# A change to a kernel

A Trainium2 kernel in raw Bass. Each change is traced through the code before it is run; then its result is given, and at the end why.

## The inputs

From the reference program:

~~~python
D_MODEL = 1024
BATCH = 1
SEQ = 256
DEPTH = 2
CTX_LEN = 256
GRID_W = 64
N_HEADS = 8
N_KV_HEADS = 2
HEAD_DIM = 64
ATTN_W = N_HEADS * HEAD_DIM
KV_W = N_KV_HEADS * HEAD_DIM
CONV_W = D_MODEL - ATTN_W
MIX_W = ATTN_W + CONV_W
IN_W = ATTN_W + 2 * KV_W + 2 * CONV_W
CONV_K = 31
D_FF = 2816
N_EXPERTS = 8
TOP_K = 2
Q_BLOCK = 128
ROPE_THETA = 10000.0
EPS = 1e-6
kernel_name = "hybrid_attn_conformer_moe_prefix_dit"
_drawn_inputs = setup_inputs
def setup_inputs(seed: int = 0) -> dict:
    key = jax.random.key(seed)
    ks = jax.random.split(key, 32)
    f32 = jnp.float32
    n_dense = (DEPTH + 1) // 2
    n_moe = DEPTH // 2
    def nrm(k, shape, scale):
        return jax.random.normal(k, shape, f32) * scale
    return dict(
        x=nrm(ks[0], (BATCH, SEQ, D_MODEL), 1.0),
        c=nrm(ks[1], (BATCH, D_MODEL), 1.0),
        ctx=nrm(ks[2], (BATCH, CTX_LEN, D_MODEL), 1.0),
        c_ctx=nrm(ks[3], (D_MODEL,), 1.0),
        w_ada=nrm(ks[4], (DEPTH, D_MODEL, 6 * D_MODEL), D_MODEL ** -0.5),
        b_ada=nrm(ks[5], (DEPTH, 6 * D_MODEL), 0.01),
        norm1_g=1.0 + nrm(ks[6], (DEPTH, D_MODEL), 0.01),
        w_in=nrm(ks[7], (DEPTH, D_MODEL, IN_W), D_MODEL ** -0.5),
        q_norm_g=1.0 + nrm(ks[8], (DEPTH, HEAD_DIM), 0.01),
        k_norm_g=1.0 + nrm(ks[9], (DEPTH, HEAD_DIM), 0.01),
        dw_w=nrm(ks[10], (DEPTH, CONV_K, CONV_W), CONV_K ** -0.5),
        dw_b=nrm(ks[11], (DEPTH, CONV_W), 0.01),
        conv_ln_g=1.0 + nrm(ks[12], (DEPTH, CONV_W), 0.01),
        conv_ln_b=nrm(ks[13], (DEPTH, CONV_W), 0.01),
        w_out=nrm(ks[14], (DEPTH, MIX_W, D_MODEL), MIX_W ** -0.5),
        norm2_g=1.0 + nrm(ks[15], (DEPTH, D_MODEL), 0.01),
        ffn_w1=nrm(ks[16], (n_dense, D_MODEL, D_FF), D_MODEL ** -0.5),
        ffn_w3=nrm(ks[17], (n_dense, D_MODEL, D_FF), D_MODEL ** -0.5),
        ffn_w2=nrm(ks[18], (n_dense, D_FF, D_MODEL), D_FF ** -0.5),
        router_w=nrm(ks[19], (n_moe, D_MODEL, N_EXPERTS), D_MODEL ** -0.5),
        router_b=nrm(ks[20], (n_moe, N_EXPERTS), 0.01),
        exp_w1=nrm(ks[21], (n_moe, N_EXPERTS, D_MODEL, D_FF), D_MODEL ** -0.5),
        exp_w3=nrm(ks[22], (n_moe, N_EXPERTS, D_MODEL, D_FF), D_MODEL ** -0.5),
        exp_w2=nrm(ks[23], (n_moe, N_EXPERTS, D_FF, D_MODEL), D_FF ** -0.5),
        final_g=1.0 + nrm(ks[24], (D_MODEL,), 0.01),
    )
def setup_inputs(seed=0):
    import zlib
    import numpy as np
    out = dict(_drawn_inputs(seed))
    spreads = {}
    factors = {'norm1_g': 8.0,
     'q_norm_g': 8.0,
     'k_norm_g': 8.0,
     'dw_b': 8.0,
     'conv_ln_g': 4.259,
     'conv_ln_b': 5.171,
     'router_b': 30.343,
     'final_g': 32.361,
     'norm2_g': 3.202}
    for name, (base, spread) in spreads.items():
        noise = np.random.default_rng([zlib.crc32(name.encode()), seed]).standard_normal(out[name].shape)
        drawn = base * np.exp(spread * noise) if base else spread * noise
        out[name] = __import__('jax').numpy.asarray(drawn.astype(out[name].dtype))
    for name, factor in factors.items():
        out[name] = (out[name] * factor).astype(out[name].dtype)
    return out
~~~

## The kernel

This version passes the check below. Parts that the changes do not touch are left out, as marked.

~~~python
from contextlib import ExitStack
import concourse.bass as bass
from concourse import mybir
ALU = mybir.AluOpType
ACT = mybir.ActivationFunctionType
F32 = mybir.dt.float32
F32R = mybir.dt.float32r
AX = mybir.AxisListType.X
P = 128
D = 1024
KT = D // P
S = 256
TT = 2 * S
HD = 64
NQ = 512
NC = 4
INW = 1792
TAPS = 31
PAD = TAPS // 2
FF = 2816
NF = FF // P
NE = 8
EPS = 1e-6
BLOCK = 32
BLOCKS = 3
C = BLOCK * BLOCKS
ROUNDS = -(-S // C)
BIG = 1000.0
SLOTS = 5
SLOT = 2 * 3 * D
OFF = [s * SLOT for s in range(SLOTS)]
TAIL = OFF[4] + SLOT
RING = TAIL + 3 * D
MOE0 = 56
STAGE = SLOTS - 1
LN_MEAN = [[7, 8, 9, 10], [1, 1, 1, 1]]
LN_SUB = [12, 2]
LN_VAR = [15, 6]
TAPS_AT_UNIT = [[7, 8], [8, 9], [9, 9], [8, 9]]
TAPS_AT_HEAD = [10, 11, 8, 11, 7, 0]
TAPS_AT_PAIR = 6
IN_TILES = 14
V_TILE = 8
MOD_TURNS = [(0, 0), (0, 1), (0, 2), (1, 1), (1, 2), (1, 0)]
MOD_PIECES = [(l, b, n) for l, b in MOD_TURNS for n in ([0, 3, 1, 2] if (l, b) == (1, 0) else range(4))]
QK_ORDER = [4, 0, 1, 2, 3]
TILE_ORDER = [list(range(IN_TILES)), [0, 1, 2, 3, 8, 4, 5, 6, 7, 9, 10, 11, 12, 13]]
LAYER = IN_TILES + KT
DIAGONALS = [(0, k) for k in range(TAPS)] + [(1, k) for k in range(TAPS - 3, TAPS)]
UNIT_DONE_AT = [[2, 4, 6, 8], [2, 4, 7, 9]]
UNIT = 2048
RING_AT = [(3, 0), (3, 1), (3, 2), (4, 0), (4, 1), (4, 2), (2, 2), (2, 0), (2, 1), (0, 0), (0, 1), (0, 2),
           (1, 0), (1, 1), (1, 2), (5, 0)]
UNITS_HELD = len(RING_AT)
CH = 3
WIDTH = [1024, 1024, 768]
NG = NE * CH
ROW_UNITS = [w // 256 for w in WIDTH]
SMALL = [1, 3, 5, 7]
LARGE = [i for i in range(NE) if i not in SMALL]
RANK_OF_POSITION = [0] + [1 + (SMALL + LARGE[1:]).index(i) for i in range(1, NE)]
BLOCKS_OF = [2 if i in SMALL else BLOCKS for i in range(NE)]
BLOCK_ORDER = [[1, 0] if i in SMALL else [0, 1, 2] for i in range(NE)]
# ... lines 64 to 70 stand in the diff
SELECTS = len(GATHERS) + 1
def unit_at(v):
    s, third = RING_AT[v % UNITS_HELD]
    return OFF[0] + s * SLOT + third * UNIT
def unit_numbers():
    h, y, n = {}, {}, 0
    for g in range(NG + 1):
        if g < NG:
            for p in range(KT // 2):
                for m in range(2):
                    h[g, p, m] = n
                    n += 1
        if g:
            for u in range(ROW_UNITS[(g - 1) % CH]):
                y[g - 1, u] = n
                n += 1
    return h, y, n
H_UNIT, Y_UNIT, UNITS = unit_numbers()
def slots(i):
    return BLOCK * BLOCKS_OF[i]
def first_row(i):
    return sum(slots(p) for p in range(i))
def before(i, r, small, large):
    each = [small if p in SMALL else large for p in range(NE)]
    return r * sum(each) + sum(each[:i])
def before_group(g, r, small, large):
    return before(g // CH, r, CH * small, CH * large) + (g % CH) * (small if g // CH in SMALL else large)
CONSTS = ["ident", "mean_d", "mean_head", "mean_conv", "rot", "halves", "before", "ones"]
SEL = 8
FIRST = SEL + 2 * P
COS = SEL + len(CONSTS) * P
SIN = COS + S
IOTA = SIN + S
REV = IOTA + ROUNDS * C
KEY = REV + NE
RANK = KEY + NE
CAP = RANK + NE
LINE = CAP + NE
NCONST = LINE + NE
def backbone(nc, t, out):
    with ExitStack() as ctx:
        def sb(name, cols, rows=P):
            return ctx.enter_context(nc.sbuf_tensor(name, [rows, cols], F32))
        def sem(name):
            return ctx.enter_context(nc.semaphore(name))
        def view(name, cols, base, at):
            return nc.alloc_sbuf_tensor_at(name, [P, cols], F32R, offset=base + 4 * at)
        ring = sb("weight_ring", RING)
        ring_base = nc.sbuf_base - 4 * RING
        slot_r = [view(f"slot_halves_{i}", SLOT, ring_base, OFF[i]) for i in range(SLOTS)]
        tail_r = view("tail_halves", RING - TAIL, ring_base, TAIL)
        xT_base = nc.sbuf_base
        xT = sb("xT", KT * TT)
        hT_base = nc.sbuf_base
        hT = sb("hT", KT * TT)
        hT_r = view("hT_halves", KT * TT, hT_base, 0)
        scr_base = nc.sbuf_base
        scr = sb("scratch", 8192)
        scr_r = view("scratch_halves", 8192, scr_base, 0)
        con_base = nc.sbuf_base
        con = sb("constants", NCONST)
        vec1 = sb("vec1", 112)
        vec2 = sb("vec2", 60)
        dwt = sb("conv_weights", 248)
        rows = scr[:, 0:4 * P]
# ... lines 136 to 153 left out
        bank = [ctx.enter_context(nc.psum_tensor(f"bank{i}", [P, 512], F32)) for i in range(8)]
# ... lines 155 to 157 left out
        def const(name):
            i = SEL + CONSTS.index(name) * P
# ... lines 160 to 178 left out
        held = nc.alloc_sbuf_tensor_at("gathered", [P, 3 * 2048], F32, offset=xT_base + 4 * 2048)
# ... lines 180 to 196 left out
        def chunk_width(g):
            return WIDTH[g % CH] // 2
        def turned(g):
            return turned_at[g == NG - 1]
# ... lines 201 to 235 left out
        tok_mm, tok_ready, lg_mm, dm_ready, ed_ready, mask_ready, pos_mm, pos_ready = (
            sem(n) for n in ["tok_mm", "tok_ready", "lg_mm", "dm_ready", "ed_ready", "mask_ready",
# ... lines 238 to 240 left out
        sel_ready, gather_mm, gathered, row_mm, row_copied = (
            sem(n) for n in ["sel_ready", "gather_mm", "gathered", "row_mm", "row_copied"])
# ... lines 243 to 272 left out
        def ada(l, b, n, s):
            F[l]["ada"][b, n] = fill([(KT, 512, 0, k_major(t["w_ada"][l], 512 * (4 * b + n), 512 * (4 * b + n + 1)))],
                                     (mod_mm, MOD_PIECES.index((l, b, n)) + 1), s)
# ... lines 276 to 347 left out
               [tail_r[:, i * TT:(i + 1) * TT] for i in range(6)]
        def piece(h, halves=False):
            n, half = divmod(h, 2)
            return slot(F[0]["w13"][n // 2], KT, 256, half * KT * 256, halves)[:, :, (n % 2) * P:(n % 2 + 1) * P]
        def f2_row(n, halves=False):
            return slot(F[0]["w2"][n // 2], 2, D, 0, halves)[:, n % 2, :]
        def piece_count(h):
            return h + 1 if h < 4 else KT + h + 1
        def h_count(k):
            return 5 + k
        def second_count(n, a):
            return KT + 2 * NF + 2 * n + 1 + a
        def mixer_tile(g, halves=False):
            l, i = divmod(g, LAYER)
            if i >= IN_TILES:
                j = i - IN_TILES
                return slot(F[l]["wo"][j // 4], KT, 512, 0, halves)[:, :, j % 4 * P:(j % 4 + 1) * P]
            w = TILE_ORDER[l][i]
            if w < V_TILE:
                c, half = divmod(w, 2)
                u = slot(F[l]["u"][c // 2], 2 * KT, 256, 0, halves)
                return u[:, half * KT:(half + 1) * KT, c % 2 * P:(c % 2 + 1) * P]
            at = 640 if w == V_TILE else 128 * QK_ORDER[w - V_TILE - 1]
            return slot(F[l]["qkv"], KT, 768, 0, halves)[:, :, at:at + P]
        def mixer_hi(g):
            l, i = divmod(g, LAYER)
            if l == 0:
                if i < IN_TILES:
                    s_, at = [(0, 4096), (0, 5120), (2, 5120)][i % 3]
                else:
                    s_, at = [(0, 4096), (0, 5120), (2, 4096), (2, 5120)][(i - IN_TILES) % 4]
            elif i < IN_TILES:
                if i == 4:
                    s_, at = 1, 2048
                else:
                    s_, at = [(2, 4096), (2, 5120), (3, 4096), (3, 5120)][(i if i < 4 else i - 1) % 4]
            else:
                j = i - IN_TILES
                s_, at = [(2, 0), (2, 1024), (2, 2048), (2, 3072), (1, 4096), (1, 5120), (0, 4096), (0, 5120)][j]
            return slot_r[s_][:, at:at + KT * P].rearrange("p (k n) -> p k n", k=KT)
        def pairs(l):
            u = [(c, qt, 0, 0) for c in range(NC) for qt in range(2)]
            if l == 0:
                u += [(c, qt, 2, 1) for c in range(NC) for qt in range(2)]
            return u
        def query_column(pair):
            c, qt, _, sg = pair
            return 8 * c + 2 * (2 * sg + qt)
        def tap_order(l):
            if l == 0:
                order = [0] * 15 + [0, 1] * 15 + [1, 2] * 15 + [2, 3] * 15 + [3] * 15
            else:
                order = [1] * 20 + [1, 2] * 7 + [2] * 3 + [2, 3] * 20 + [3] * 10
            done, steps = [0] * NC, []
            before = {}
            for n, c in enumerate(order):
                steps.append((c, done[c] + 1, before.get(c)))
                before[c] = n + 1
                done[c] += 1
            assert done == ([0, TAPS - 4, TAPS - 1, TAPS - 1] if l else [TAPS - 1] * NC)
            return steps
        TAP_STEPS = [4 * (TAPS - 1), 3 * (TAPS - 1) - 3]
        DIAG_AT_TILE = 5
        DIAG_AT_HEAD = [4, 4, 3, 2, 1, 0, 0]
        segs = [[0, 1], [0]]
# ... lines 413 to 424 stand in the diff
            return r * sum(each) + sum(each[:i])
        pv = posm[:, 0:2 * NE].rearrange("p (e n) -> p e n", n=2)
        cv = comb[:, 0:2 * NE].rearrange("p (e n) -> p e n", n=2)
        placed, gate_last = (att[:, a:a + n].rearrange("p (e n) -> p e n", n=2) for a, n in ((16, 2 * NE), (32, 2)))
        of_position = scr[:, 7424:7488].rearrange("p (i e) -> p i e", e=NE)
        parts = scr[:, 7488:7616]
        key, rank, held_by, at_position, over, slots_by, line_by = (att[:, 40 + i * NE:48 + i * NE] for i in range(7))
        def rounds(eng, body, end):
            assert ROUNDS == 3
            body(0)
            eng.wait_ge(most_ready, 1)
            n = eng.value_load(most[0:1, 0:1], min_val=0, max_val=S)
            with eng.If(n > C):
                end(0, False)
                body(1)
                end(1, False)
                body(2)
                end(2, True)
            with eng.Else():
                end(0, True)
        block = ctx.enter_context(nc.Block())
        @block.sync
        def _(sp):
            sp.dma_start(xtok[:, 0:2, :], t["x"][0].rearrange("(n p) d -> p n d", p=P)).then_inc(x_in, 16)
            sp.dma_start(xtok[:, 2:4, :], t["ctx"][0].rearrange("(n p) d -> p n d", p=P)).then_inc(ctx_in, 16)
            for n, (parts, free) in enumerate(fills):
                if n >= SLOTS:
                    sp.wait_ge(*freed[n])
                for dst, src in parts:
                    sp.dma_start(dst, src).then_inc(filled[slot_of[n]], 16)
                if n == F[0]["qkv"]:
                    sp.dma_start(con[:, FIRST:], t["constants"][:, FIRST:]).then_inc(rest_in, 16)
                if n == F[0]["wo"][1]:
                    sp.dma_start(rw[:, :].rearrange("p (k e) -> p k e", k=KT),
                                 t["router_w"][0].rearrange("(k p) e -> p k e", p=P)).then_inc(vec_in, 16)
                    sp.dma_start(rb[:, :], t["router_b"][0:1, :].to_broadcast([P, NE])).then_inc(vec_in, 16)
            def load(v, dst, src):
                if v >= UNITS_HELD:
                    sp.wait_ge(unit_done, v - UNITS_HELD + 1)
                elif v < 7:
                    sp.wait_ge(mx_mm, 2 * IN_TILES)
                else:
                    sp.wait_ge(L[1]["wo_mm"], 4 if v < 11 else KT)
                sp.dma_start(dst, src).then_inc(unit_in[v % UNITS_HELD], 16)
            def expert_weights(r):
                expert = {}
                def of_expert(name, e):
                    return t[name][0, e] if e == 0 else t[name][0, bass.ds(expert[e], 1)].rearrange("a k n -> (a k) n")
                def first(g):
                    e, j = divmod(g, CH)
                    w = WIDTH[j]
                    if e and j == 0:
                        sp.wait_ge(most_ready, 1)
                        expert[e] = sp.value_load(expert_at[0:1, e:e + 1], min_val=0, max_val=NE - 1)
                    for p in range(KT // 2):
                        for m, name in enumerate(["exp_w3", "exp_w1"]):
                            v = UNITS * r + H_UNIT[g, p, m]
                            load(v, unit(v, w), of_expert(name, e).rearrange("(k p) n -> p k n", p=P)[
                                :, 2 * p:2 * p + 2, j * 1024:j * 1024 + w])
                def second(g):
                    e, j = divmod(g, CH)
                    for u in range(ROW_UNITS[j]):
                        v = UNITS * r + Y_UNIT[g, u]
                        f0 = j * 1024 + u * 256
                        load(v, unit(v, D), of_expert("exp_w2", e)[f0:f0 + 256, :].rearrange("(q p) n -> p q n", p=P))
                for g in range(NG):
# ... lines 491 to 493 left out
                second(NG - 1)
# ... lines 495 to 504 left out
        def _(pe):
# ... lines 506 to 545 left out
            def modulate(l, b, n):
                turn = MOD_TURNS.index((l, b))
                if n == 0:
                    pe.wait_ge(mod_row, turn + 3)
# ... lines 550 to 556 left out
            def turn_modulation(l, b):
                turn = MOD_TURNS.index((l, b))
                pe.wait_ge(mod_row, turn + 4)
                pe.wait_ge(mod_done, turn)
                for n in range(4):
                    i = pe.transpose(bank[7][:, n * P:(n + 1) * P], mrow[turn % 2][:, n * P:(n + 1) * P], ident)
# ... lines 563 to 918 left out
            def landed_unit(v):
                pe.wait_ge(unit_in[v % UNITS_HELD], unit_base[v % UNITS_HELD] + 16 * (v // UNITS_HELD + 1))
            def gather(r, turn, i_, ps):
                pe.wait_ge(sel_ready, SELECTS * r + turn + 1)
                cols = C * len(GATHERS[turn])
                for c in range(FILL_ROWS[turn]):
                    k = FILL_ROWS[turn] * i_ + c
                    if r + turn == 0:
                        pe.wait_ge(tok_ready, 2 if k < KT // 2 else 4)
                    for n in range(2):
                        i = mm(ps[:, c * cols:(c + 1) * cols], h2_rows[:, n, k * P:(k + 1) * P], sel_at[turn][n],
                               start=(n == 0), stop=(n == 1))
                i.then_inc(gather_mm, 1)
            def residual_rows(pr):
                half, n = divmod(pr, 2)
                for c in range(4):
                    i = pe.transpose(bank[ROW_BANK[pr + 1]][:, c * P:(c + 1) * P], xv[:, 4 * half + c, n * P:(n + 1) * P], ident)
                i.then_inc(row_mm, 1)
            def gate_rows():
                for half in range(2):
                    for c in range(4):
                        i = mm(bank[ROW_BANK[0]][HD * half:HD * half + HD, c * P:(c + 1) * P],
                               mods[1][:, 40 + 4 * half + c, 0:1].to_broadcast([P, HD]), ident, start=True, stop=True)
                i.then_inc(row_mm, 1)
            def slots_of_tokens(r, ps):
                pe.wait_ge(sel_ready, SELECTS * (r + 1))
                for n in range(2):
                    i = pe.transpose(ps[:, n * P:(n + 1) * P], sel_last[n], ident)
                i.then_inc(gather_mm, 1)
            def scatter(n):
                for half in range(2):
                    part = slice(HD * half, HD * half + HD)
                    mm(bank[SCATTER_BANK[2 * n + half]][:, :], to_token[part, n, :], rows_01[part, :],
                       start=True, stop=True).then_inc(scatter_mm, 1)
            def second_unit(r, g, u):
                e, j = divmod(g, CH)
                cw = chunk_width(g)
                at01, at2 = turned(g)
                v = UNITS * r + Y_UNIT[g, u]
                w2 = unit(v, D)
                if u == 0:
                    pe.wait_ge(a_t01, NG * r + g + 1)
                    if e not in SMALL:
                        pe.wait_ge(a_t2, before_group(g, r, 0, 1) + 1)
                    if j == 0 and NE * r + e:
                        pe.wait_ge(yt_ready, before(e, r, 1, 2))
                landed_unit(v)
                first, last = j == 0 and u == 0, j == CH - 1 and u == ROW_UNITS[j] - 1
                def at(tile):
                    return divmod(tile, cw // P)
                for i_ in range(2):
                    a, q = at(2 * u + i_)
                    for half in range(2):
                        for b in range(2):
                            c0 = q * P + b * HD + a * BLOCK
                            quarter = slice((2 * half + b) * BLOCK, (2 * half + b + 1) * BLOCK)
                            i = mm(bank[6][quarter, :], at01[:, c0:c0 + BLOCK], w2[:, i_, half * 512:(half + 1) * 512],
                                   start=(first and i_ == 0), stop=(last and i_ == 1))
                    if i_ == 0 and e not in SMALL:
                        for half in range(2):
                            for i2 in range(2):
                                a2, q2 = at(2 * u + i2)
                                c0 = q2 * HD + a2 * BLOCK
                                quarter = slice((2 * half + i2) * BLOCK, (2 * half + i2 + 1) * BLOCK)
# ... lines 983 to 989 stand in the diff
                    pe.wait_ge(a_tok, before_group(g, r, 2, 3) + 2)
                    for q in range(nq):
                        i = pe.transpose(s01[:, q * P:(q + 1) * P], act_01[:, q * P:(q + 1) * P], ident)
                    i.then_inc(a_mm, 1)
                    if g // CH not in SMALL:
                        pe.wait_ge(a_tok, before_group(g, r, 2, 3) + 3)
                        for q in range(nq):
                            i = pe.transpose(s2[:, q * HD:(q + 1) * HD], act_2[:, q * P:(q + 1) * P], ident[0:HD, 0:HD])
                        i.then_inc(a_mm, 1)
                def pair(g, p):
                    e = g // CH
                    cw = chunk_width(g)
                    v3, v1 = UNITS * r + H_UNIT[g, p, 0], UNITS * r + H_UNIT[g, p, 1]
                    w3, w1 = unit(v3, 2 * cw), unit(v1, 2 * cw)
                    landed_unit(v3)
                    landed_unit(v1)
                    for kk in range(2):
                        k = 2 * p + kk
                        for b in BLOCK_ORDER[e]:
                            ps = sums(g, b)
                            last = b == BLOCK_ORDER[e][-1]
                            for job in range(4):
                                w = w1 if (job < 2) == (b == 1) else w3
                                a = job % 2
                                i = mm(ps[BLOCK * job:BLOCK * (job + 1), 0:cw], gathered_block(e, k, b),
                                       w[:, kk, a * cw:(a + 1) * cw], start=(k == 0), stop=(k == KT - 1))
                                if kk == 1 and last and a == 1:
# ... lines 1017 to 1030 stand in the diff
                    if g == 1 and r == 0:
                        pe.wait_ge(pos_ready, 2)
                    if g == ROW_STEP + 1 and r == 0:
                        pe.wait_ge(row_copied, 5)
                    if g == NG - 1:
                        pe.wait_ge(gathered, FILLS * (r + 1))
# ... lines 1037 to 1043 stand in the diff
                            if p == 0:
                                pe.wait_ge(L[1]["x1"], KT)
# ... lines 1046 to 1052 stand in the diff
                            if p >= 2:
                                pe.wait_ge(gathered, fill_of(turn_, k - 1, r))
                            gather(r, turn_, k, fill_sums(g, p))
                        if g == NG - 2 and p == 2:
                            slots_of_tokens(r, sums(g - 1, 2))
                    if g:
                        for u in range(ROW_UNITS[(g - 1) % CH]):
# ... lines 1060 to 1066 stand in the diff
                for n in range(2):
                    scatter(n)
            rounds(pe, experts, last_scatter)
        @block.gpsimd
        def _(pool):
            def rows_fetched(r):
                pool.wait_ge(row_index, r + 1)
                pool.wait_ge(row_kept, kept_before(NE - 1, r))
                for i in range(4):
                    pool.indirect_dma_start(chosen[i], None, rows_kept[:, :],
                                            bass.IndirectOffsetOnAxis(ap=row_at[:, i:i + 1], axis=0)
                                            ).then_inc(row_back, 16)
            rounds(pool, rows_fetched, lambda r, last: None)
        @block.scalar
        def _(act):
            act.dma_start(con[:, 0:FIRST], t["constants"][:, 0:FIRST]).then_inc(const_in, 16)
            act.dma_start(crows[0:8, :], t["c"].rearrange("b (a p) -> (b a) p", p=P)).then_inc(c_in, 16)
            act.dma_start(crows[8:16, :], t["c_ctx"].rearrange("(a p) -> a p", p=P)).then_inc(c_in, 16)
            act.dma_start(rows[0:48, 0:P], t["b_ada"][0].rearrange("(a p) -> a p", p=P)).then_inc(rows_in, 16)
            act.dma_start(rows[48:96, 0:P], t["b_ada"][1].rearrange("(a p) -> a p", p=P)).then_inc(rows_in, 16)
            at = 0
            for name, n in [("norm1_g", 16), ("norm2_g", 16), ("dw_b", 8), ("conv_ln_g", 8), ("conv_ln_b", 8)]:
                act.dma_start(rows[at:at + n, P:2 * P],
                              t[name].rearrange("l (a p) -> (l a) p", p=P)).then_inc(rows_in, 16)
                at += n
            for i, name in enumerate(["q_norm_g", "k_norm_g"]):
                for h in range(2):
                    act.dma_start(rows[at + 2 * i:at + 2 * i + 2, P + h * HD:P + (h + 1) * HD],
                                  t[name]).then_inc(rows_in, 16)
            for l in range(2):
                act.dma_start(rows[0:TAPS * NC, (2 + l) * P:(3 + l) * P],
                              t["dw_w"][l].rearrange("k (a p) -> (k a) p", p=P)).then_inc(rows_in, 16)
            f = act.activation
            def root_table(i):
                f(spare[0:1, i:i + 1], eps[0:1, 0:1], ACT.Sqrt)
            def norm_root(number, T, done, ps=bank[4]):
                act.wait_ge(norm_mm, number)
                f(rstd[0:T // 4, 0:P], ps[0:T // 4, 0:P], ACT.Sqrt, bias=eps[0:T // 4, 0:1]).then_inc(done, 1)
            def root(dst, bank_, T, stat, n, done):
                act.wait_ge(stat, n)
                f(dst[:, 0:T], bank_[:, 0:T], ACT.Sqrt, bias=eps[:, 0:1]).then_inc(done, 1)
            act.wait_ge(eps_ready, 1)
            act.wait_ge(vec_ready, 1)
            for v in range(2):
                f(silu_cv[:, :, v], vec1[:, 96 + 8 * v:104 + 8 * v], ACT.Silu).then_inc(silu_ready, 1)
            root_table(0)
            for c in range(0, KT, 2):
                act.wait_ge(xt_mm, c + 1)
                f(xv[:, c, :], bank[c][:, :], ACT.Copy).then_inc(xt_even, 1)
            def first_rows(n):
                act.wait_ge(mod_mm, n + 1)
                f(mrow0[n], bank[[2, 3, 6, 0][n]][:, :], ACT.Copy).then_inc(mod_row, 1)
            def modulation_rows(l, b):
                turn = MOD_TURNS.index((l, b))
                act.wait_ge(mod_mm, 4 * turn + 4)
                if turn >= 3:
                    act.wait_ge(mod_t, turn - 1)
                f(mrow[turn % 2], bank[6][:, :], ACT.Copy).then_inc(mod_row, 1)
            def mixer_halves(l, i):
                if l == 0 and i < IN_TILES:
                    if i >= 3:
                        act.wait_ge(mx_mm, i - 2)
                elif l == 0:
                    act.wait_ge(mx_mm, IN_TILES)
                    act.wait_ge(mod_t, 5)
# ... lines 1132 to 1384 left out
                        act.wait_ge(f_mm, 2 * n + 1)
                        f(aT[n], bank[n % 2][:, :], ACT.Silu).then_inc(f_silu, 1)
                        if 0 < n < NF - 1:
                            piece_halves(2 * n + 2)
                            piece_halves(2 * n + 3)
                    for n in range(2, NF):
                        second_halves(n)
                        if n in (19, 20):
                            mixer_halves(1, 2 * n - 38)
                            mixer_halves(1, 2 * n - 37)
                        if n == 21:
                            mixer_halves(1, 4)
            act.wait_ge(lg_mm, 1)
            f(lgT[1], bank[4][32:32 + NE, 0:P], ACT.Copy).then_inc(lg_ready, 1)
            for b in range(4):
                act.wait_ge(tok_mm, b + 1)
                f(h2_rows[:, b % 2, (b // 2) * 512:(b // 2 + 1) * 512], bank[b][:, :], ACT.Copy).then_inc(tok_ready, 1)
            act.wait_ge(dm_ready, 1)
            f(rt[:, 122:124], rt[:, 120:122], ACT.Exp).then_inc(ed_ready, 1)
            def rows_kept_of(e, r):
                if r:
                    act.wait_ge(row_back, 64 * r)
                for z, (rows_, b, n) in enumerate([(rows_01, 0, HD), (rows_2, 2, BLOCK)][:BLOCKS_OF[e] - 1]):
                    act.wait_ge(yt_ready, before(e, r, 1, 2) + z + 1)
                    for half in range(2):
                        at = first_row(e) + b * BLOCK
                        act.dma_start(rows_kept[at:at + n, half * 512:(half + 1) * 512],
                                      rows_[HD * half:HD * half + n, :]).then_inc(row_kept, 16)
            def experts(r):
                def gathered_rows(turn, i_, ps):
                    act.wait_ge(gather_mm, fill_of(turn, i_ + 1, r))
                    m, ks = len(GATHERS[turn]), FILL_ROWS[turn]
                    at = PLACE[GATHERS[turn][0]] * KT * C
                    to = held[:, at:at + m * KT * C].rearrange("p (b k t) -> p k b t", b=m, k=KT)
                    f(to[:, ks * i_:ks * i_ + ks, :, :], ps[:, 0:ks * m * C].rearrange("p (k b t) -> p k b t", k=ks, b=m),
                      ACT.Copy).then_inc(gathered, 1)
                def gated(g):
                    cw = chunk_width(g)
                    e = g // CH
                    act.wait_ge(a_mm, before_group(g, r, 1, 2))
                    for n, b in enumerate(BLOCK_ORDER[e]):
                        if n < BLOCKS_OF[e] - 1:
                            act.wait_ge(h_done, before_group(g, r, 1, 2) + n + 1)
                        else:
                            act.wait_ge(unit_done, UNITS * r + H_UNIT[g, KT // 2 - 1, 1] + 1)
                        part = slice(0, HD) if b == 1 else slice(HD, P)
                        f(act_rows(b)[:, 0:cw], sums(g, b)[part, 0:cw], ACT.Silu).then_inc(a_silu, 1)
                def first_turned(g):
                    cw = chunk_width(g)
                    act.wait_ge(a_mm, before_group(g, r, 1, 2) + 1)
                    f(turned(g)[0][:, 0:cw], sums(g, 0)[:, 0:cw], ACT.Copy).then_inc(a_t01, 1)
                def rows_shifted(e):
                    act.wait_ge(unit_done, UNITS * r + Y_UNIT[CH * e + CH - 1, ROW_UNITS[CH - 1] - 1] + 1)
                    if (NE - 1) * r + e:
                        act.wait_ge(row_kept, kept_before(e, r))
                    for half in range(2):
                        f(rows_2[HD * half:HD * half + BLOCK, :],
                          bank[7][HD * half + BLOCK:HD * half + HD, :], ACT.Copy).then_inc(y_shift, 1)
                if r:
                    act.wait_ge(row_added, 4 * r)
                    act.wait_ge(scatter_mm, 4 * r)
                for i_ in range(4):
                    gathered_rows(0, i_, bank[FIRST_FILL_BANK[i_]])
                for g in range(NG):
# ... lines 1449 to 1456 stand in the diff
                        for turn_, k in fills_at(g, p):
                            gathered_rows(turn_, k, fill_sums(g, p))
                    if g == NG - 2:
# ... lines 1460 to 1465 stand in the diff
                    act.wait_ge(gather_mm, FILLS * (r + 1))
                    act.dma_start(final_b, t["final_g"].rearrange("(a d) -> a d", a=1).to_broadcast([P, D])
                                  ).then_inc(final_in, 16)
                    root_table(4 + r)
                    act.wait_ge(row_added, 4 * (r + 1))
                    for i_ in range(4):
                        n, half = divmod(i_, 2)
                        act.wait_ge(scatter_added, 4 * r + i_ + 1)
                        f(hT[:, i_ * 512:(i_ + 1) * 512], ftok[:, n, half, :], ACT.Square,
                          accum_out=att[:, 2 * n + half:2 * n + half + 1]).then_inc(sqf, 1)
                    for n in range(2):
                        act.wait_ge(sumf, n + 1)
                        f(att[:, 6 + n:7 + n], att[:, 4 + n:5 + n], ACT.Sqrt, bias=eps[:, 0:1],
                          scale=1 / D).then_inc(rootf, 1)
            rounds(act, experts, last_rows)
        @block.vector
        def _(dve):
            chain = [0]
            def link(ins):
                chain[0] += 1
                ins.then_inc(dve_chain, 1)
                dve.wait_ge(dve_chain, chain[0])
            ts, tt, stt = dve.tensor_scalar, dve.tensor_tensor, dve.scalar_tensor_tensor
            link(dve.memset(silu_c[:, :], 0.0))
            dve.memset(eps[:, :], EPS).then_inc(eps_ready, 1)
            dve.wait_ge(vec_mm, 1)
            dve.tensor_copy(vec1[:, 96:112], bank[7][:, 0:16]).then_inc(vec_ready, 1)
            for c in range(1, KT, 2):
                dve.wait_ge(xt_mm, c + 1)
                dve.tensor_copy(xv[:, c, :], bank[c][:, :]).then_inc(xt_odd, 1)
            dve.memset(ypad[:, :, :, 0:PAD], 0.0)
            link(dve.memset(ypad[:, :, :, PAD + S:], 0.0))
            def norm_invert(number, T):
                dve.reciprocal(rstd[0:T // 4, 0:P], rstd[0:T // 4, 0:P]).then_inc(norm_inv, 1)
                dve.wait_ge(norm_spread, number)
            def scale(c, T, done):
                tt(hv[:, c, 0:T], xv[:, c, 0:T], bank[5][:, 0:T], ALU.mult).then_inc(done, 1)
            def residual(ps, l, c, gate, sg, done):
                x = xv[:, c, sg * S:(sg + 1) * S]
                stt(out=x, in0=ps[:, sg * S:(sg + 1) * S], scalar=mods[l][:, gate + c, sg:sg + 1],
                    in1=x, op0=ALU.mult, op1=ALU.add).then_inc(done, 1)
            def mixer_rest(l, i):
                g = LAYER * l + i
                dve.wait_ge(mx_hi, g + 1)
                tt(mixer_tile(g, True), mixer_tile(g), mixer_hi(g).bitcast(F32), ALU.subtract).then_inc(mx_lo, 1)
            def x_rest(l, k):
                dve.wait_ge(hx_hi, 2 * KT * l + k + 1)
                T = S if l and k >= KT else TT
                hi = (x_hi if k < KT else mix_hi)[l][k % KT]
                tt(x_lo[k % KT][:, 0:T], hv[:, k % KT, 0:T], hi.bitcast(F32), ALU.subtract).then_inc(hx_lo, 1)
            def piece_rest(h):
                dve.wait_ge(hi_ready, piece_count(h))
                tt(piece(h, True), piece(h), piece_head(h).bitcast(F32), ALU.subtract).then_inc(lo_ready, 1)
            def second_rest(n):
                dve.wait_ge(hi_ready, second_count(n, 0))
                tt(f2_row(n, True), f2_row(n), f2_hi[n % 2].bitcast(F32), ALU.subtract).then_inc(lo_ready, 1)
                dve.wait_ge(hi_ready, second_count(n, 1))
                tt(a_lo[n], aT[n], a_hi[n % 2].bitcast(F32), ALU.subtract).then_inc(lo_ready, 1)
            def modulation(l, b):
                turn = MOD_TURNS.index((l, b))
                dve.wait_ge(mod_t, turn + 1)
                lo = 16 * b
                bias = vec1[:, l * 48 + lo:l * 48 + lo + 16].rearrange("p (m v) -> p m v", v=1).to_broadcast([P, 16, 2])
                ps = bank[7][:, :].rearrange("p (m q) -> p m q", q=32)[:, :, 0:2]
# ... lines 1530 to 1538 left out
                dve.wait_ge(mod_done, turn + 1)
# ... lines 1540 to 1855 left out
            def rows_scaled(e, r):
                dve.wait_ge(unit_done, UNITS * r + Y_UNIT[CH * e + CH - 1, ROW_UNITS[CH - 1] - 1] + 1)
# ... lines 1858 to 1914 left out
            def experts(r):
# ... lines 1916 to 1918 left out
                def select(turn):
                    if turn < 2 and r:
                        dve.wait_ge(gather_mm, fill_of(3, KT, r - 1))
                    elif turn == 2:
                        dve.wait_ge(gather_mm, fill_of(1, 4, r))
                        if r == 0:
                            dve.wait_ge(row_mm, 5)
                    elif turn == 3:
                        dve.wait_ge(gather_mm, fill_of(2, 4, r))
                    for n in range(2):
                        to = sel_at[turn][n]
                        for i_, e in enumerate(GATHERS[turn]):
                            at = (placed if turn else pv)[:, e, n:n + 1]
# ... lines 1932 to 1941 left out
                def gated(g):
                    cw = chunk_width(g)
                    for n, b in enumerate(BLOCK_ORDER[g // CH]):
# ... lines 1945 to 1952 left out
                def rows_copied():
                    dve.wait_ge(row_mm, 1)
                    dve.tensor_copy(gate_b, bank[ROW_BANK[0]][:, :]).then_inc(row_copied, 1)
                    for pr in range(4):
                        half, n = divmod(pr, 2)
                        dve.wait_ge(row_mm, pr + 2)
                        dve.tensor_copy(ftok[:, n, half, :], bank[ROW_BANK[pr + 1]][:, :]).then_inc(row_copied, 1)
# ... lines 1960 to 1967 left out
                for g in range(NG):
                    e, j = divmod(g, CH)
                    if e and j == 1:
                        rows_scaled(e - 1, r)
                    if g and (g - 1) // CH not in SMALL:
# ... lines 1973 to 1983 left out
                    elif g == NG - 1:
# ... lines 1985 to 2013 left out
            rounds(dve, experts, last_rows)
# ... lines 2015 to 2059 left out
~~~

## The check

Each version is built for the chip and then run in the instruction-level simulator with its race detector on. The run must end, and the outputs must be finite and agree with the reference within bounds. A version can fail by a data race, a semaphore race, a deadlock, NaN or inf, wrong values, a read of memory that it has not written, or a refusal by the build. The simulator fills memory that was never written with NaN and refuses most reads of bytes that still belong to an earlier tile. The race detector takes semaphore waits and drains, with what follows from them, as order. Queue order serves between TensorE's matmuls and transposes, except in the row-tile case below; on another engine it does not order a compute instruction's write after an earlier compute instruction's read, whatever the distance. It also counts as data races, when nothing orders them, two engines on one PSUM bank and 32-partition quadrant, reads included; two matmuls from different row tiles of one tiling mode into one bank and quadrant; and two Pool instructions in which different Q7 cores both read or both write the same 16 partitions, the cores being counted from each operand's start partition. A wait on an engine's compute instruction covers its earlier compute instructions. Most reads of SBUF or PSUM bytes last written under another tensor's name are refused, padding included.

## Change 1, to the kernel above

~~~diff
--- before.py
+++ after.py
@@ -64,7 +64,7 @@
 PLACE = [3, 4, 5, 6, 1, 2, 3, 0]
 GATHERS = [(0,), (1,), (2, 3), (7, 4, 5, 6)]
 FILL_ROWS = [2, 2, 2, 1]
-FILL_STEPS = [None, [(1, 0), (1, 1), (2, 0), (2, 1)], [(4, 0), (4, 1), (5, 0), (5, 1)],
+FILL_STEPS = [None, None, [(4, 0), (4, 1), (5, 0), (5, 1)],
               [(g, p) for g in (10, 11) for p in range(4)]]
 FIRST_FILL = [0, 4, 8, 12]
 FILLS = 21
@@ -413,12 +413,13 @@
         def fill_of(turn, i, r):
             return FILLS * r + FIRST_FILL[turn] + i
         def fills_at(g, spot):
-            return [(turn, FILL_STEPS[turn].index((g, spot))) for turn in (1, 2, 3) if (g, spot) in FILL_STEPS[turn]]
+            return [(turn, FILL_STEPS[turn].index((g, spot))) for turn in (2, 3) if (g, spot) in FILL_STEPS[turn]]
         def fill_sums(g, spot):
             return sums(g - 1, 2 - spot % 2)
         FIRST_FILL_BANK = [7, 6, 5, 3]
         ROW_STEP = CH
-        ROW_BANK = [5, 2, 5, 2, 5]
+        ROW_BANK = [2, 2, 2, 2, 5]
+        NEXT_FILL_BANK = 5
         SCATTER_BANK = [0, 1, 2, 5]
         def kept_before(i, r):
             each = [32 if p in SMALL else 64 for p in range(NE - 1)]
@@ -983,7 +984,7 @@
                                 mm(bank[7][quarter, :], at2[:, c0:c0 + BLOCK], w2[:, i2, half * 512:(half + 1) * 512],
                                    start=first, stop=last)
                 i.then_inc(unit_done, 1)
-            def experts(r):
+            def expert_steps(r, begin, end):
                 def turn(g):
                     s01, s2 = sums(g, 0), sums(g, 1)
                     nq = chunk_width(g) // P
@@ -1017,14 +1018,17 @@
                                     i.then_inc(unit_done, 1)
                             if k == KT - 1 and not last:
                                 i.then_inc(h_done, 1)
-                if r:
+                if r and begin == 0:
                     pe.wait_ge(yt_ready, before(0, r, 1, 2))
                     pe.wait_ge(scatter_added, 4 * r)
-                for i_ in range(4):
-                    gather(r, 0, i_, bank[FIRST_FILL_BANK[i_]])
-                for g in range(NG):
+                if begin == 0:
+                    gather(r, 0, 0, bank[FIRST_FILL_BANK[0]])
+                    gather(r, 0, 1, bank[FIRST_FILL_BANK[1]])
+                    if r == 0:
+                        pe.wait_ge(tok_ready, 4)
+                for g in range(begin, end):
                     e, j = divmod(g, CH)
-                    for turn_ in (1, 2, 3):
+                    for turn_ in (2, 3):
                         if g in [step + 1 for step, _ in FILL_STEPS[turn_]]:
                             done = [step < g for step, _ in FILL_STEPS[turn_]].count(True)
                             pe.wait_ge(gathered, fill_of(turn_, done, r))
@@ -1037,7 +1041,15 @@
                     for p in range(KT // 2):
                         if g == 0:
                             pe.wait_ge(gathered, fill_of(0, p + 1, r))
+                        if g == CH:
+                            pe.wait_ge(gathered, fill_of(1, p + 1, r))
+                            if p < 3:
+                                gather(r, 1, p + 1, bank[NEXT_FILL_BANK])
                         pair(g, p)
+                        if g == CH - 1 and p == KT // 2 - 1:
+                            gather(r, 1, 0, bank[NEXT_FILL_BANK])
+                        if g == 0 and p < 2:
+                            gather(r, 0, p + 2, bank[FIRST_FILL_BANK[p + 2]])
                         if g and p == 0:
                             turn(g - 1)
                         if g == ROW_STEP and r == 0:
@@ -1046,7 +1058,9 @@
                                 gate_rows()
                             else:
                                 pe.wait_ge(row_copied, p)
-                            residual_rows(p)
+                                residual_rows(p - 1)
+                            if p == KT // 2 - 1:
+                                residual_rows(p)
                         for turn_, k in fills_at(g, p):
                             if p == 1 and (g - 1) // CH not in SMALL:
                                 pe.wait_ge(a_t2, before_group(g - 1, r, 0, 1) + 1)
@@ -1060,7 +1074,10 @@
                             if g == NG - 1 and u == 2:
                                 turn(g)
                             second_unit(r, g - 1, u)
+            def experts(r):
+                expert_steps(r, 0, NG - 1)
             def last_scatter(r, last):
+                expert_steps(r, NG - 1, NG)
                 for u in range(ROW_UNITS[CH - 1]):
                     second_unit(r, NG - 1, u)
                 pe.wait_ge(yt_ready, before(0, r + 1, 1, 2))
@@ -1449,8 +1466,13 @@
                     e, j = divmod(g, CH)
                     if e and j == 1 and e - 1 not in SMALL:
                         rows_shifted(e - 1)
+                    if g == CH:
+                        gathered_rows(1, 1, bank[NEXT_FILL_BANK])
                     if g:
                         first_turned(g - 1)
+                    if g == CH:
+                        gathered_rows(1, 2, bank[NEXT_FILL_BANK])
+                        gathered_rows(1, 3, bank[NEXT_FILL_BANK])
                     if e and j == 1:
                         rows_kept_of(e - 1, r)
                     for p in range(KT // 2):
@@ -1460,6 +1482,8 @@
                         act.wait_ge(gather_mm, FILLS * (r + 1))
                         f(held[:, 4864:5120], sums(g - 1, 2)[:, 0:2 * P], ACT.Copy).then_inc(gathered, 1)
                     gated(g)
+                    if g == CH - 1:
+                        gathered_rows(1, 0, bank[NEXT_FILL_BANK])
                 first_turned(NG - 1)
             def last_rows(r, last):
                 if last:
~~~

### Trace

1. Hunks in order.
   - `FILL_STEPS[1]` becomes None.
   - `fills_at` covers turns 2 and 3 only.
   - `ROW_BANK` becomes [2,2,2,2,5], and `NEXT_FILL_BANK = 5` is new.
   - PE's `experts(r)` becomes `expert_steps(r, begin, end)`. Turn 0 issues two gathers before the loop and two inside g=0, with an added `tok_ready` wait.
   - Turn 1 gathers move to the end of g=2 and to g=3, in bank 5.
   - Residual rows move one spot later.
   - PE's g=23 moves into `last_scatter`.
   - ScalarE's copies of turn 1 move to g=2 and g=3.

2. Is None still indexed? The printed users are `fills_at` and PE's loop `for turn_ in (2, 3)`, both narrowed. `SELECTS` uses `GATHERS`. The fill counts are 4+4+4+8+1 = 21, still `FILLS`. No printed line touches the None.

3. Which banks does `sums` use? Its definition is left out. The printed code points to banks 0,1,2 for even g and 3,4,5 for odd g: the old rows at g=3 used bank 5 first, which small expert 1 leaves free, and then bank 2 after `turn(2)`. The following steps use this map.

4. Turn 0, r=0. PE gathers fill 0 to bank 7 and fill 1 to bank 6, reaching `gather_mm` 2, then waits `tok_ready` 4. Does pair(0,0) overwrite banks 0..2 while ScalarE still copies tokens out of them? The added wait closes that. At p=0 PE waits `gathered` 1, runs the pair with k=0,1, then gathers k=4,5 to bank 5. At p=1 it waits 2 and gathers k=6,7 to bank 3. At p=2 and p=3 it waits 3 and 4. ScalarE copies in order 7,6,5,3 and each copy needs only a gather already issued, so there is no cycle. At g=1 the pairs write banks 3 to 5 and bank 6 is used by `second_unit`; `gathered` 4 was awaited at g=0, p=3.

5. Turn 0, r=1. The `yt_ready` and `scatter_added` waits stand under `r and begin == 0`, ahead of the first gather. Bank 5, a scatter bank, is therefore read out before its gather.

6. Turn 1, first gather: after pair(2,3), into bank 5. Could readers of group 1's third block still be there? `turn(1)` ran at g=2, p=0 and waited `a_tok` at `before_group(1, r, 2, 3) + 3`, the third product of group 1. Its increment is in left-out VectorE lines, but `turn` uses it before transposing `act_2`, so it follows the product, which needs ScalarE's Silu. Both reads of bank 5 are behind it. `gather_mm` becomes 5.

7. ScalarE at g=2: `gated(2)` waits `a_mm` 4 (turns 0 and 1) and the end of pair(2,3), all issued earlier on PE. Then `gathered_rows(1, 0, ...)` raises `gathered` to 5. Meanwhile PE's `second_unit(r, 1, u)` needs `a_t01` 2, produced by `first_turned(1)` before `gated(2)`. This is acyclic.

8. g=3.
   - p=0: PE waits `gathered` 5, gathers fill 1 (`gather_mm` 6), runs the pair with k=0,1 and does `turn(2)`.
   - ScalarE copies fill 1 (`gathered` 6), then `first_turned(2)` waits `a_mm` 5, raised by `turn(2)`.
   - p=1: PE waits 6 and gathers fill 2, which ScalarE copies after `first_turned(2)`.
   - p=2: PE waits 7 and gathers fill 3. p=3: PE waits 8.
   
   Every rewrite of bank 5 follows the copy of the previous fill. PE never needs a ScalarE action queued behind a later gather.

9. Rows at g=3, r=0.
   - p=0: gate rows to bank 2 after `turn(2)`, whose `a_tok` +3 wait covers the third block of group 2.
   - p=1: waits `row_copied` 1, residual 0 to bank 2. p=2: waits 2, residual 1 to bank 2.
   - p=3: waits 3, residual 2 to bank 2, then residual 3 to bank 5.
   
   Is bank 5 free then? `gathered` 8 was awaited at the start of p=3. VectorE reads `ROW_BANK[pr + 1]` after `row_mm` `pr + 2`: 2,3,4 give bank 2 and 5 gives bank 5, matching. Group 4 waits `row_copied` 5, so fill 2,0 in bank 5 at g=4 and the bank 2 fill at g=5 are behind the copies.

10. Deadlock with VectorE's `select(2)`? It waits `gather_mm` 8 and, at r=0, `row_mm` 5. `row_mm` 5 needs `row_copied` 3, so the call must already stand after `rows_copied`; its place is left out. `gather_mm` 8 comes at p=2, before `row_mm` 5. At r=1 it needs PE's `turn(2)`, hence `gated(2)` on VectorE, which precedes the row spot.

11. Does later reading of `sel_at[1]` meet a writer? The printed writer `select(2)` waits `fill_of(1, 4, r)`, and `select(0/1)` of the next round waits turn 3's last gather. `rows_copied` writes `gate_b` and `ftok` from `row_mm` 1 on, which formerly covered all turn 1 gathers and now covers only two. Whether those tensors alias `sel_at[1]` is in left-out lines, a residual risk. Expert 1's destination is held columns 3072 to 3839, clear of `xv`, whose 4096 columns end at held 2047. Residual reads are unharmed.

12. Accumulation: each gather column range opens with `start=(n == 0)` and closes before the next range. Bank 5 has no open group, since expert 1 uses only blocks 1 and 0. The rows and gathers there use full row tiles, so no two row tiles meet in one bank.

13. The split at NG-1: g=0..22 in the body, g=23 in `end`, in both branches. Does PE's earlier `most_ready` wait block? SyncE already needs it for expert 1's weights at g=3, which PE consumes, so it is raised by then. SyncE and ScalarE issue group 23's loads and copies in their bodies independently, and PE supplies the increments in `end`. `turn(23)` is inside g=23 at u=2, and `last_scatter` itself uses only `second_unit`, which is defined outside. The r=1 and r=2 order is body, end, body, end, so every count is raised in the same order as before.

14. No certain fault is found. The riskiest new access is bank 5 shared by turn 1 fills and residual 3, closed by `pe.wait_ge(gathered, fill_of(1, p + 1, r))`. The remaining doubt is aliasing of `sel_at[1]` with the row copies, which would be a race. The forecast is a pass.

Verdict before the run: it passes the check (chance of passing: 83 in 100).

### Result

The version passed the check. It also gave the right result on a Trainium2 chip.

## Why change 1 passed

A near version failed with a data race:

~~~text
PsumBankConflict: PSUM bank conflict (core 0): DVE READ(bank2) and the earlier PE WRITE(bank2) both use PSUM bank 2, partitions 0-31, and nothing orders them: the earlier instruction is PE instruction #4516 and engine DVE is only synchronized with PE instructions through #4512.
Prior Instruction I-9151 :  PE Matmult out=[dt.float32@bank2_set+384:[[512, 128], [1, 128]]] in=[dt.float32@constants_set+8:[[1872, 128], [1, 128]], dt.float32@xT_set+1536:[[4096, 128], [1, 128]]] start_tensor_calc=True stop_tensor_calc=True is_transpose=True tile_size=(128, 128) tile_position=(0, 0)  update:S[row_mm]++1
[cut]
~~~

From that version to this one:

~~~diff
--- before.py
+++ after.py
@@ -419,5 +419,5 @@
         FIRST_FILL_BANK = [7, 6, 5, 3]
         ROW_STEP = CH
-        ROW_BANK = [2, 2, 2, 2, 2]
+        ROW_BANK = [2, 2, 2, 2, 5]
         NEXT_FILL_BANK = 5
         SCATTER_BANK = [0, 1, 2, 5]
@@ -1059,5 +1059,7 @@
                             else:
                                 pe.wait_ge(row_copied, p)
-                            residual_rows(p)
+                                residual_rows(p - 1)
+                            if p == KT // 2 - 1:
+                                residual_rows(p)
                         for turn_, k in fills_at(g, p):
                             if p == 1 and (g - 1) // CH not in SMALL:
~~~

The easiest break is bank 2 at g=3, r=0. Four of the five row groups pass through it (`ROW_BANK = [2, 2, 2, 2, 5]`), written by TensorE and read by VectorE. At p=0 PE now issues only `gate_rows()`. Each later spot runs `pe.wait_ge(row_copied, p)` and then `residual_rows(p - 1)`, so each rewrite of bank 2 follows the copy of its previous contents. Residual 3 has no `row_copied` wait of its own. It goes to bank 5, whose last gather was copied before `gathered` reached 8, awaited at p=3.

The near version called `residual_rows(p)` at p=0 directly after `gate_rows()`, in the same bank, with no wait on `row_copied` 1. Its message shows that pair. The PE write at bank2+384 reading `xT_set+1536` is c=3 of `residual_rows(0)`. It is PE #4516 and VectorE is synchronized only through #4512, four transposes earlier, which is the last matmul of the gate rows. The read is therefore likely the `gate_b` copy. The skill's PSUM page gives the rule: two engines on one bank and quadrant need an order, reads included, and the chip raises `PSUM_COLLISION`. The near version on a chip: not run.

The trace in hindsight. The forecast was right. Step 9 decided it: it walked p=0 to p=3, matched each `row_copied` wait to a bank 2 rewrite, and closed bank 5 with `gathered` 8. Its counts hold on recount. Step 14 ranked the bank 5 sharing as riskiest, while the near run failed in bank 2.

Step 13 is false in "`last_scatter` itself uses only `second_unit`": the function also calls `expert_steps` and `scatter`. Step 1 is too broad in "Residual rows move one spot later": residual 0, 1 and 2 do, while residual 3 stays at p=3, as step 9 itself has it.

Steps 3, 10 and 11 rested on left-out lines: the map of `sums`, the place of `select(2)`, and the addresses of `sel_at[1]`, `gate_b` and `ftok`. The passing run shows no race from the aliasing doubt and no cycle from `select(2)`.

To carry over. When a change funnels several PSUM hand-offs through one bank, check for each rewrite, the first included, that the writer waits for the other engine's copy of the previous contents, or uses a bank already shown free.
